# A change to a kernel

A Trainium2 kernel in raw Bass. Each change is traced through the code before it is run; then its result is given, and at the end why.

## The inputs

From the reference program:

~~~python
D_MODEL = 1024
BATCH = 1
SEQ = 256
DEPTH = 2
N_MIXERS = 2
N_DIFF = (DEPTH + 1) // 2
N_RET = DEPTH // 2
DA_HEADS = 8
DA_HEAD_DIM = 64
DA_V_DIM = 2 * DA_HEAD_DIM
Q_BLOCK = 128
RET_HEADS = 4
RET_DK = 256
RET_DV = 512
RET_CHUNK = 128
N_EXPERTS = 64
TOP_K = 8
N_GROUPS = 8
TOPK_GROUPS = 4
EXPERT_FF = 256
SHARED_FF = 256
ROUTED_SCALE = 2.5
DISPATCH_BLOCK = 128
EPS = 1e-6
kernel_name = "hybrid_diffattn_retnet_moe_adaln"
_drawn_inputs = setup_inputs
def setup_inputs(seed: int = 0) -> dict:
    key = jax.random.key(seed)
    ks = jax.random.split(key, 25)
    D, F, SF, E = D_MODEL, EXPERT_FF, SHARED_FF, N_EXPERTS
    nrm = lambda k, shape, s: jax.random.normal(k, shape, jnp.float32) * s
    gain = lambda k, shape: 1.0 + 0.02 * jax.random.normal(k, shape, jnp.float32)
    ret_in = 2 * RET_HEADS * RET_DK + 2 * RET_HEADS * RET_DV
    return {
        "x": nrm(ks[0], (BATCH, SEQ, D), 1.0),
        "c": nrm(ks[1], (BATCH, D), 1.0),
        "norm_mix": gain(ks[2], (DEPTH, D)),
        "norm_ffn": gain(ks[3], (DEPTH, D)),
        "ada_w": nrm(ks[4], (DEPTH, D, 6 * D), 0.5 * D ** -0.5),
        "ada_b": nrm(ks[5], (DEPTH, 6 * D), 0.02),
        "da_w_in": nrm(ks[6], (N_DIFF, D, 6 * DA_HEADS * DA_HEAD_DIM), D ** -0.5),
        "da_w_out": nrm(ks[7], (N_DIFF, DA_HEADS * DA_V_DIM, D), (DA_HEADS * DA_V_DIM) ** -0.5),
        "da_lq1": nrm(ks[8], (N_DIFF, DA_HEAD_DIM), 0.1),
        "da_lk1": nrm(ks[9], (N_DIFF, DA_HEAD_DIM), 0.1),
        "da_lq2": nrm(ks[10], (N_DIFF, DA_HEAD_DIM), 0.1),
        "da_lk2": nrm(ks[11], (N_DIFF, DA_HEAD_DIM), 0.1),
        "da_subln": gain(ks[12], (N_DIFF, DA_V_DIM)),
        "ret_w_in": nrm(ks[13], (N_RET, D, ret_in), D ** -0.5),
        "ret_w_out": nrm(ks[14], (N_RET, RET_HEADS * RET_DV, D), (RET_HEADS * RET_DV) ** -0.5),
        "ret_gn": gain(ks[15], (N_RET, RET_HEADS * RET_DV)),
        "router_w": nrm(ks[16], (DEPTH, D, E), D ** -0.5),
        "router_b": nrm(ks[17], (DEPTH, E), 0.01),
        "exp_w1": nrm(ks[18], (DEPTH, E, D, F), D ** -0.5),
        "exp_w3": nrm(ks[19], (DEPTH, E, D, F), D ** -0.5),
        "exp_w2": nrm(ks[20], (DEPTH, E, F, D), F ** -0.5),
        "sh_w1": nrm(ks[21], (DEPTH, D, SF), D ** -0.5),
        "sh_w3": nrm(ks[22], (DEPTH, D, SF), D ** -0.5),
        "sh_w2": nrm(ks[23], (DEPTH, SF, D), SF ** -0.5),
        "final_norm": gain(ks[24], (D,)),
    }
def setup_inputs(seed=0):
    import zlib
    import numpy as np
    out = dict(_drawn_inputs(seed))
    spreads = {}
    factors = {'da_lk1': 4.382, 'da_lq2': 4.776, 'ret_gn': 6.727, 'final_norm': 2.847}
    for name, (base, spread) in spreads.items():
        noise = np.random.default_rng([zlib.crc32(name.encode()), seed]).standard_normal(out[name].shape)
        drawn = base * np.exp(spread * noise) if base else spread * noise
        out[name] = __import__('jax').numpy.asarray(drawn.astype(out[name].dtype))
    for name, factor in factors.items():
        out[name] = (out[name] * factor).astype(out[name].dtype)
    return out
~~~

## The kernel

This version passes the check below. Parts that the changes do not touch are left out, as marked.

~~~python
import math
from contextlib import ExitStack
import concourse.bass as bass
from concourse import mybir
F32 = mybir.dt.float32
BF16 = mybir.dt.bfloat16
F32R = mybir.dt.float32r
I32 = mybir.dt.int32
ALU = mybir.AluOpType
ACT = mybir.ActivationFunctionType
AX_X = mybir.AxisListType.X
P = 128
# ... lines 13 to 18 left out
GROUPS, TOPG, TOPK = 8, 4, 8
ROUTED_SCALE = 2.5
# ... lines 21 to 41 left out
def trunk(nc, x, c, norm_mix, norm_ffn, ada_w, ada_b, da_w_in, da_w_out, da_lq1, da_lk1, da_lq2, da_lk2,
          da_subln, ret_w_in, ret_w_out, ret_gn, router_w, router_b, exp_w1, exp_w3, exp_w2,
          sh_w1, sh_w3, sh_w2, final_norm, out):
    _, T, D = x.shape
    TC, KD = T // P, D // P
    E = router_w.shape[2]
# ... lines 48 to 52 left out
    DEPTH = 2
    DA_ITEMS = 2 * DA_HEADS
    order, MOE0 = plan_stream()
    where = {key: n for n, key in enumerate(order) if key[0] != "pad"}
    loads = [sum(1 for m in range(n % RING, n + 1, RING) if order[m][0] != "pad") for n in range(len(order))]
    assert all(MOE0[l] % 2 == 0 for l in range(DEPTH))
    with ExitStack() as ctx:
# ... lines 60 to 65 left out
        def sem(name):
            return ctx.enter_context(nc.semaphore(name))
        ring, ring_r = zip(*(sb2(f"ring{i}", 2 * TW) for i in range(RING // 2)))
        X = sb("X", [P, TC, D])
# ... lines 70 to 76 left out
        arena, arena_r = sb2("arena", 12288)
        ident = sb("ident", [P, P])
        upper = sb("upper", [P, P], BF16)
        ones = sb("ones", [P, P], BF16)
# ... lines 81 to 87 left out
        expert_id = sb("expert_id", [E, 2], BF16)
        before = sb("before", [P, GROUPS, GROUPS])
# ... lines 90 to 94 left out
        lexp = sb("lexp", [P, 2])
# ... lines 96 to 99 left out
        rw = sb("rw", [P, KD, DEPTH * E])
        rb = sb("rb", [P, DEPTH, E])
# ... lines 102 to 107 stand in the diff
        mod_dram = nc.dram_tensor("mod_dram", [DEPTH, 6, D], F32, kind="Internal").ap()
        mrow0 = arena[:, 6144:6656].rearrange("p (s n) -> p s n", s=2)
# ... lines 110 to 139 left out
        def high_of(key):
            kind, l, i = key
            return first_high[i] if (kind, l) == ("mix_in", 1) and i < 3 else high[kind, l][i % 2]
        rw_hi = arena_r[:, 8192:9216].rearrange("p (k m) -> p k m", k=KD)
        rw_lo = arena_r[:, 9216:10240].rearrange("p (k m) -> p k m", k=KD)
        da_junk = mods[:, 5 * D + 256:5 * D + 512].rearrange("p (b d) -> p b d", b=2)
        ret_junk = cb.rearrange("p k m -> p (k m)").bitcast(BF16)
        parts = arena[:, 0:3072].bitcast(BF16).rearrange("p (c r d) -> p c r d", c=TC, r=3)
        xg = arena[:, 8832:9856].rearrange("p (k n) -> p k n", k=KD)
        y = arena_r[:, 3072:5120].rearrange("p (r d) -> p r d", r=2)
        S = arena_r[:, 5120:5376]
        Pg = arena[:, 5376:5504].bitcast(BF16).rearrange("p (c n) -> p c n", c=TC)
        sg = arena[:, 5760:6272]
        eh = arena[:, 6272:6528].rearrange("p (b n) -> p b n", b=2)
        ehT = arena[:, 6528:6784].rearrange("p (b n) -> p b n", b=2)
        marks = arena[:, 10210:10212]
# ... lines 156 to 161 left out
        at_rank = arena[0:E, 5632:5664].bitcast(BF16)
        key_own = arena[0:E, 5664:5665]
# ... lines 164 to 172 stand in the diff
        shT = arena[:, 6784:7296].rearrange("p (b t) -> p b t", b=2)
        score = arena[:, 7296:7424].rearrange("p (c e) -> p c e", c=TC)
        choice = arena[:, 7424:7552].rearrange("p (c e) -> p c e", c=TC)
        masked = arena[:, 7552:7680].rearrange("p (c e) -> p c e", c=TC)
        chosen = arena[:, 7680:7808].rearrange("p (c e) -> p c e", c=TC)
# ... lines 178 to 183 left out
        wsum = arena[:, 8240:8242]
        winv = arena[:, 8242:8244]
        mb = arena[:, 8244:8308].bitcast(BF16).rearrange("p (c e) -> p c e", c=TC)
        rank = arena[:, 10080:10208].rearrange("p (e c) -> p e c", c=TC)
        weight = arena[:, 8436:8564].rearrange("p (c e) -> p c e", c=TC)
# ... lines 189 to 195 left out
        landed = [sem(f"landed{i}") for i in range(RING)]
        third_in = [sem(f"third_in{t}") for t in range(6)]
# ... lines 198 to 204 stand in the diff
            sem(n) for n in ("ada_done", "bank_rows_read", "rows_ready", "row0_ready"))
        mod_T_in = [sem(f"mod_T_in{n}") for n in range(4)]
        w_hi, w_lo, rw_rounded, rw_split, oT_full, oT_hi, oT_split = (
# ... lines 208 to 215 stand in the diff
        o_meansq, o_root, o_normed, o_turned, oT_unused = (
            sem(n) for n in ("o_meansq", "o_root", "o_normed", "o_turned", "oT_ready"))
        o_sumsq = sem("o_sumsq")
        lam_sums, lam_exp = sem("lam_sums"), sem("lam_exp")
        decay_arg, decay_exp, decay_ready = sem("decay_arg"), sem("decay_exp"), sem("decay_ready")
        out_done, first_rows_out, x_new = sem("out_done"), sem("first_rows_out"), sem("x_new")
        part_hi, rest_ready, part_mid, parts_ready = (sem(n) for n in ("part_hi", "rest_ready", "part_mid", "parts_ready"))
        scoresT_ready, weights_ready = sem("scoresT_ready"), sem("weights_ready")
        logits_done, scores_ready, chosen_ready, ranks_done, route_ready = (
            sem(n) for n in ("logits_done", "scores_ready", "chosen_ready", "ranks_done", "route_ready"))
        at_rank_ready, experts_placed, limits_ready = (sem(n) for n in ("at_rank_ready", "experts_placed", "limits_ready"))
        sh_up, sh_silu, sh_ready, sh_down = (sem(n) for n in ("sh_up", "sh_silu", "sh_ready", "sh_down"))
        U = [{n: sem(f"{n}{l}") for n in (
# ... lines 229 to 248 left out
        def slot(n):
            return ring[n % RING // 2][:, (n % 2) * TW:(n % 2 + 1) * TW]
        def slot_r(n):
            return ring_r[n % RING // 2][:, (n % 2) * TW:(n % 2 + 1) * TW]
# ... lines 253 to 259 left out
        for i in range(3, 12):
            turns.append(("proj", i))
            if i % 3 < 2:
                turns.append(("ada", 2 * (i // 3) - 2 + i % 3))
        turns += [("ada", k) for k in range(6, 9)]
        proj0_bank = {i: banks[7 * (n % 2)] for n, (kind, i) in enumerate(turns) if kind == "proj"}
        proj1_bank = {i: banks[3 + (i % 4 if i < 16 else (i + 1) % 2)] for i in range(24)}
        ada_bank = {k: banks[7 * (n % 2)] for n, (kind, k) in enumerate(turns) if kind == "ada"}
        ada_bank[9] = banks[4]
        split = [("mix_in", 0, i) for i in range(12)] + [("mix_out", 0, i) for i in range(4)] + [("shared", 0, i) for i in range(2)]
        split += [("mix_in", 1, i) for i in range(24)] + [("mix_out", 1, i) for i in range(8)] + [("shared", 1, i) for i in range(2)]
        def parts_of(key):
# ... lines 272 to 346 left out
        def _(pool):
            steps = [0]
            def step(ins):
                ins.then_inc(pool_step, 1)
                steps[0] += 1
                pool.wait_ge(pool_step, steps[0])
# ... lines 353 to 357 left out
            for q in range(4):
                pool.dma_start(brow0[32 * q:32 * q + 1, :, :],
# ... lines 360 to 367 stand in the diff
            nc.gpsimd.memset(ones[:, :], 1.0)
            nc.gpsimd.tensor_copy(ident16[:, :], ident[:, :])
            step(nc.gpsimd.iota(dist[:, :], pattern=[[-1, T]], base=T - P, channel_multiplier=1,
                                allow_small_or_imprecise_dtypes=True))
            step(nc.gpsimd.affine_select(out=dist[:, :], in_=dist[:, :], compare_op=ALU.is_ge, fill=FAR, base=T - P,
                                         pattern=[[-1, T]], channel_multiplier=1))
# ... lines 374 to 390 left out
            for e, key in enumerate((4 * FIRST, 3 * FIRST, -FIRST, -2 * FIRST, 2 * FIRST, FIRST)):
                step(nc.gpsimd.affine_select(out=key_row[:, :], in_=key_row[:, :], compare_op=ALU.not_equal, fill=key, base=-e,
                                             pattern=[[1, E]], channel_multiplier=0))
# ... lines 394 to 402 stand in the diff
                for q in range(4):
                    pool.dma_start(mod_dram[l, first:first + count].rearrange("s (q n) -> q s n", q=4)[q:q + 1],
                                   rows[32 * q:32 * q + 1, :, :]).then_inc(rows_stored, 16)
# ... lines 406 to 428 left out
            for hd in range(RET_HEADS):
                ins = nc.gpsimd.affine_select(out=decay[:, hd, :], in_=decay[:, hd, :], compare_op=ALU.is_ge, fill=0.0,
                                              base=0, pattern=[[1, T]], channel_multiplier=-1)
# ... lines 432 to 439 left out
            for l in range(DEPTH):
                pool.dma_start(rw[:, :, E * l:E * (l + 1)], router_w[l].rearrange("(p k) e -> p k e", k=KD)).then_inc(late_consts_in, 16)
                pool.dma_start(rb[:, l, :], router_b[l:l + 1, :].broadcast_to([P, E])).then_inc(late_consts_in, 16)
            pool.dma_start(gn[:, :], ret_gn.rearrange("a (c p) -> p (a c)", p=P), allow_slow_non_contiguous=True
                           ).then_inc(late_consts_in, 16)
            store_rows(0, 5, 1, 10)
            pool.wait_ge(rows_stored, 192)
# ... lines 447 to 458 stand in the diff
                                   ).then_inc(last_gain, 16)
# ... lines 460 to 498 left out
        def _(act):
# ... lines 500 to 502 left out
            nc.scalar.activation(cs[:, :], cT[:, :], ACT.Silu).then_inc(c_silu, 1)
            def release(k):
                act.sem_inc(tiles_used, k)
            norms = [0]
            def load_root_table():
# ... lines 508 to 514 stand in the diff
                        act.wait_ge(x_in, 16)
                    else:
                        act.wait_ge(x_new, TC * (n - 1) + tc + 1)
                    nc.scalar.activation(h[:, tc, :], X[:, tc, :], ACT.Square, accum_out=ss[:, tc:tc + 1]
                                         ).then_inc(sumsq, 1)
                act.wait_ge(meansq, n + 1)
                nc.scalar.activation(rs[:, 0:TC], ss[:, 0:TC], ACT.Sqrt).then_inc(root, 1)
# ... lines 522 to 529 stand in the diff
                        ins = nc.scalar.activation(hT_full[:, k, :], banks[m][:, T * kk:T * kk + T], ACT.Identity,
# ... lines 531 to 542 stand in the diff
                    nc.scalar.copy(high_of(key), slot(where[key])).then_inc(w_hi, 1)
            norm_stats()
            for hd in range(RET_HEADS):
                log_g = math.log1p(-(2.0 ** (-5.0 - hd)))
                act.wait_ge(decay_arg, hd + 1)
                nc.scalar.activation(decay[:, hd, :], decay[:, hd, :], ACT.Exp, scale=log_g).then_inc(decay_exp, 1)
# ... lines 549 to 551 left out
            proj = [0]
            def evict_proj(dst, func=None):
                act.wait_ge(proj_done, proj[0] + 1)
                bank = proj0_bank[proj[0]] if proj[0] < 12 else proj1_bank[proj[0] - 12]
                src = bank[:, :].rearrange("p (m t) -> p m t", m=2)
                if func is None:
                    nc.scalar.copy(dst, src).then_inc(proj_out, 1)
# ... lines 559 to 562 left out
            def mixer_out(l, i):
# ... lines 564 to 583 stand in the diff
                act.wait_ge(sh_down, l + 1)
                release(MOE0[l] - where["shared", l, 2])
# ... lines 586 to 702 left out
            nc.scalar.activation(last_heads(rs), last_heads(ss), ACT.Sqrt).then_inc(o_root, 1)
# ... lines 704 to 716 stand in the diff
                elif i < 8:
# ... lines 718 to 756 left out
            for i in range(2):
                mixer_out(1, i)
# ... lines 759 to 768 stand in the diff
        def _(pe):
            def ada(l, s, bank):
# ... lines 771 to 778 left out
                ins.then_inc(ada_done, 1)
# ... lines 780 to 796 stand in the diff
                                           skip_group_check=True)
                return ins
            def w_there(*key):
                pe.wait_ge(w_lo, split.index(key) + 1)
            hTs = (hT_hi, hT_lo)
            proj = [0]
# ... lines 803 to 808 stand in the diff
                        a, b = [w[:, k, P * m:P * m + P] for w in ws], [x[:, k, :] for x in hTs]
                    ins = product(bank[:, 256 * m:256 * m + 256], a, b, k == 0, k == KD - 1)
                return ins
            def project(l, i, token_major):
                w_there("mix_in", l, i)
                if proj[0] >= 16:
                    pe.wait_ge(proj_out, proj[0] - 3)
                bank = banks[3 + proj[0] % 4]
                project_half(l, i, 0, bank, token_major)
                project_half(l, i, 1, bank, token_major).then_inc(proj_done, 1)
                proj[0] += 1
            def mix_out(l, i, tiles, src):
# ... lines 821 to 840 left out
            def moe(l):
                if l == 0:
# ... lines 843 to 851 stand in the diff
                for i in range(2):
                    if i == 0:
                        pe.wait_ge(scoresT_ready, l + 1)
                        for tc in range(TC):
                            ins = nc.tensor.transpose(banks[2][:, T + P * tc:T + P * tc + P], scoreT[:, P * tc:P * tc + P],
                                                      ident[:, :])
# ... lines 858 to 884 stand in the diff
                for tc in range(TC):
# ... lines 886 to 990 left out
                pe.wait_ge(u["bank0_read"], total + 1)
                pe.wait_ge(u["bank1_read"], total + 1)
                combine(0, last=True).then_inc(routed_done, 1)
# ... lines 994 to 1001 stand in the diff
                for k in range(KD):
# ... lines 1003 to 1037 left out
            def attend(n):
                hd, qb = n // 2, n % 2
                pe.wait_ge(aT_ready, n + 1)
                pe.wait_ge(proj_out, 3 * (n // 4) + 3)
                for kb in range(1 + qb):
# ... lines 1043 to 1049 stand in the diff
            first_half(2)
            scores(0)
# ... lines 1052 to 1101 left out
            for i in range(4):
                mix_out(0, i, 4, da_oT_of)
                if i == 0:
                    pe.wait_ge(o_normed, 2)
# ... lines 1106 to 1112 stand in the diff
                i = 16 + j
                if m == 0:
# ... lines 1115 to 1188 left out
        def _(dve):
            steps = [0]
            def step(ins):
                ins.then_inc(dve_step, 1)
                steps[0] += 1
                dve.wait_ge(dve_step, steps[0])
            dve.wait_ge(c_silu, 1)
            nc.vector.tensor_copy(cb[:, :, :], cs[:, :].unsqueeze(2).to_broadcast([P, KD, 32])).then_inc(cb_ready, 1)
            norms = [0]
            def norm_root(last=False):
                n = norms[0]
                dve.wait_ge(sumsq, TC * (n + 1))
# ... lines 1201 to 1216 stand in the diff
                        ins = nc.vector.tensor_scalar(hT_full[:, k, :], banks[m][:, T * kk:T * kk + T],
# ... lines 1218 to 1231 stand in the diff
                    for hf in range(NH):
                        ins = nc.vector.tensor_tensor(h[:, tc, 512 * hf:512 * hf + 512], banks[4 + NH * tc + hf][:, :],
# ... lines 1234 to 1249 stand in the diff
                dve.wait_ge(late_consts_in, 16 * 5)
                step(nc.vector.tensor_copy(score, banks[2][:, T:2 * T].rearrange("p (c l e) -> p c l e", c=TC, l=DEPTH)[:, :, l, :]))
# ... lines 1252 to 1274 left out
                for tc in range(TC):
                    ins = nc.vector.match_replace(chosen[:, tc, :], top8[:, tc, :], masked[:, tc, :], -3e38)
# ... lines 1277 to 1292 stand in the diff
                nc.vector.scalar_tensor_tensor(out=key_own, in0=banks[3][0:E, 3 * E:3 * E + 1], scalar=float(E), in1=key_col[:, :],
                                               op0=ALU.mult, op1=ALU.add)
# ... lines 1295 to 1297 left out
                step(nc.vector.tensor_scalar(above, keys, key_own, None, ALU.is_gt))
                step(nc.vector.tensor_reduce(rank_own, above, AX_X, ALU.add))
# ... lines 1300 to 1311 stand in the diff
                pairs = count_at.rearrange("a (q j) -> a j q", j=2)
                step(nc.vector.tensor_tensor(cmax, pairs[:, 0, :], pairs[:, 1, :], ALU.max))
                dve.wait_ge(limits_ready, l + 1)
# ... lines 1315 to 1320 stand in the diff
                nc.vector.tensor_tensor(wparts[:, :, :, 2], wrest, wparts[:, :, :, 1], ALU.subtract).then_inc(weights_ready, 1)
                dve.wait_ge(route_ready, l + 1)
# ... lines 1323 to 1378 left out
            def later_rows(k):
# ... lines 1380 to 1386 left out
                nc.vector.tensor_tensor(row, ada_bank[k][:, 0:256], row, ALU.add).then_inc(bank_rows_read, 1)
                dve.wait_ge(bank_rows_read, k + 1)
                if sec % 3 == 1:
                    gain = nrowA[:, 0, :] if l == 0 else nrowB[:, sec // 3, :]
                    nc.vector.scalar_tensor_tensor(out=row, in0=row, scalar=1.0, in1=gain,
# ... lines 1392 to 1398 stand in the diff
            nc.vector.tensor_reduce(lsum[:, :], lprod, AX_X, ALU.add).then_inc(lam_sums, 1)
            nc.vector.tensor_scalar(subs[:, :], subg[:, :], 1.0 - LAM_INIT, None, ALU.mult)
# ... lines 1401 to 1490 left out
            low_part("mix_out", 0, 1)
# ... lines 1492 to 1501 stand in the diff
                if hd >= 1:
# ... lines 1503 to 1505 left out
                nc.vector.scalar_tensor_tensor(out=ret_s[:, T:T + P], in0=banks[0][:, T:T + P], scalar=RET_DK ** -0.5,
                                               in1=decay[:, hd, 0:P], op0=ALU.mult, op1=ALU.mult).then_inc(s_ready, 1)
# ... lines 1508 to 1515 left out
            def low_yT(hd):
# ... lines 1517 to 1523 stand in the diff
            low_part("mix_in", 1, 17)
# ... lines 1525 to 1550 left out
            low_part("mix_out", 1, 3)
# ... lines 1552 to 1557 stand in the diff
            norm_root(last=True)
            dve.wait_ge(last_gain, 16)
            for tc in range(TC):
                nc.vector.scalar_tensor_tensor(out=h[:, tc, :], in0=X[:, tc, :], scalar=rs[:, tc:tc + 1], in1=gains[:, 4, :],
                                               op0=ALU.mult, op1=ALU.mult).then_inc(h_ready, 1)
# ... lines 1563 to 1584 left out
~~~

## The check

Each version is built for the chip and then run in the instruction-level simulator with its race detector on. The run must end, and the outputs must be finite and agree with the reference within bounds. A version can fail by a data race, a semaphore race, a deadlock, NaN or inf, wrong values, a read of memory that it has not written, or a refusal by the build. The simulator fills memory that was never written with NaN and refuses most reads of bytes that still belong to an earlier tile.

## Change 1, to the kernel above

~~~diff
--- before.py
+++ after.py
@@ -102,6 +102,7 @@
         soft = sb("soft", [P, 3, 2 * DA_HEADS, 2])
         decay = sb("decay", [P, RET_HEADS, T])
         ret_s = sb("ret_s", [P, T + P])
+        diag = ret_s[:, 0:TC * P].rearrange("p (c t) -> p c t", c=TC)
         ss = sb("ss", [P, 16])
         rs = sb("rs", [P, 16])
         banks = [ctx.enter_context(nc.psum_tensor(f"bank{i}", [P, 512], F32)) for i in range(8)]
@@ -164,9 +165,9 @@
         rank_own = arena[0:E, 5665:5666]
         count_own = arena[0:E, 5666:5667].bitcast(BF16)
         expert_at = arena[0:1, 5504:5568].bitcast(I32)
-        limits = arena[0:1, 10240:10464].rearrange("a (i y m) -> a i y m", y=2, m=7)
-        limits_row = arena[0:1, 10240:10464].rearrange("a (q m) -> a q m", m=7)
-        over = arena[0:1, 10464:10688].rearrange("a (q m) -> a q m", m=7)
+        limits = arena[0:1, 7808:8032].rearrange("a (i y m) -> a i y m", y=2, m=7)
+        limits_row = arena[0:1, 7808:8032].rearrange("a (q m) -> a q m", m=7)
+        over = arena[0:1, 7552:7776].rearrange("a (q m) -> a q m", m=7)
         wrest = arena[:, 7808:7936].rearrange("p (c e) -> p c e", c=TC)
         scoreT = arena[:, 6784:7040]
         w_slot = arena[:, 10208:10209]
@@ -198,7 +199,7 @@
         tiles_used = sem("tiles_used")
         c_in, consts_in, late_consts_in, x_in = sem("c_in"), sem("consts_in"), sem("late_consts_in"), sem("x_in")
         rows0_in, rowsA_in, rowsB_in = sem("rows0_in"), sem("rowsA_in"), sem("rowsB_in")
-        pool_consts, pool_step = sem("pool_consts"), sem("pool_step")
+        pool_consts, pool_step, ident_ready = sem("pool_consts"), sem("pool_step"), sem("ident_ready")
         rows_zero = sem("rows_zero")
         c_silu, cb_ready = sem("c_silu"), sem("cb_ready")
         ada_done, bank_rows_read, rows_ready, row0_ready = (
@@ -208,8 +209,8 @@
             sem(n) for n in ("w_hi", "w_lo", "rw_rounded", "rw_split", "oT_full", "oT_hi", "oT_split"))
         rows0_turned, rows_stored = sem("rows0_turned"), sem("rows_stored")
         gates_in, gate1_in, last_gain = sem("gates_in"), sem("gate1_in"), sem("last_gain")
-        sumsq, meansq, root, h_ready, h_turned, hT_act, hT_dve, hT_rounded, hT_split = (
-            sem(n) for n in ("sumsq", "meansq", "root", "h_ready", "h_turned", "hT_act", "hT_dve", "hT_rounded", "hT_split"))
+        sumsq, meansq, root, diag_ready, h_ready, h_turned, hT_act, hT_dve, hT_rounded, hT_split = (
+            sem(n) for n in ("sumsq", "meansq", "root", "diag_ready", "h_ready", "h_turned", "hT_act", "hT_dve", "hT_rounded", "hT_split"))
         proj_done, proj_out = sem("proj_done"), sem("proj_out")
         scored, s_ready, exp_done, a_ready, a_turned, aT_ready, pv_done, o_ready = (
             sem(n) for n in ("scored", "s_ready", "exp_done", "a_ready", "a_turned", "aT_ready", "pv_done", "o_ready"))
@@ -360,8 +361,9 @@
                                ada_b[0:1].rearrange("a (s q n) -> q a s n", s=6, q=4)[q, :, 0:2]).then_inc(rows0_in, 16)
                 pool.dma_start(nrow0[32 * q:32 * q + 1, 0, :], norm_mix[0:1, 256 * q:256 * (q + 1)]).then_inc(rows0_in, 16)
             step(nc.gpsimd.memset(ident[:, :], 0.0))
-            step(nc.gpsimd.affine_select(out=ident[:, :], in_=ident[:, :], compare_op=ALU.not_equal, fill=1.0, base=0,
-                                         pattern=[[-1, P]], channel_multiplier=1))
+            nc.gpsimd.affine_select(out=ident[:, :], in_=ident[:, :], compare_op=ALU.not_equal, fill=1.0, base=0,
+                                    pattern=[[-1, P]], channel_multiplier=1).then_inc(ident_ready, 1)
+            pool.wait_ge(ident_ready, 1)
             step(nc.gpsimd.memset(upper[:, :], 1.0))
             step(nc.gpsimd.affine_select(out=upper[:, :], in_=upper[:, :], compare_op=ALU.is_gt, fill=0.0, base=0,
                                          pattern=[[1, P]], channel_multiplier=-1))
@@ -394,9 +396,8 @@
                 step(nc.gpsimd.affine_select(out=key_col[:, :], in_=key_col[:, :], compare_op=ALU.not_equal, fill=key, base=-e,
                                              pattern=[[0, 1]], channel_multiplier=1))
             step(nc.gpsimd.memset(before[:, :, :], 1.0))
-            step(nc.gpsimd.affine_select(out=before[:, :, :], in_=before[:, :, :], compare_op=ALU.is_gt, fill=0.0, base=0,
-                                         pattern=[[1, GROUPS], [-1, GROUPS]], channel_multiplier=0))
-            nc.gpsimd.memset(ret_s[:, :], 0.0).then_inc(pool_consts, 1)
+            nc.gpsimd.affine_select(out=before[:, :, :], in_=before[:, :, :], compare_op=ALU.is_gt, fill=0.0, base=0,
+                                    pattern=[[1, GROUPS], [-1, GROUPS]], channel_multiplier=0).then_inc(pool_consts, 1)
             def store_rows(l, first, count, ready):
                 pool.wait_ge(rows_ready, ready)
                 rows = browB[:, first:first + count, :] if l == 1 else row5 if first == 5 else browA[:, first - 2:first - 2 + count, :]
@@ -447,12 +448,11 @@
             spread(0, 5, gates_in)
             for l in range(DEPTH):
                 u = U[l]
-                pool.wait_ge(sh_up, l + 1)
+                pool.wait_ge(chosen_ready, l + 1)
                 nc.gpsimd.iota(limits[:, :, 0, :], pattern=[[0, STEPS], [SLOTS, 7]], base=SLOTS, channel_multiplier=0,
                                allow_small_or_imprecise_dtypes=True)
                 nc.gpsimd.iota(limits[:, :, 1, :], pattern=[[0, STEPS], [SLOTS // 2, 7]], base=SLOTS // 2, channel_multiplier=0,
                                allow_small_or_imprecise_dtypes=True).then_inc(limits_ready, 1)
-                nc.gpsimd.memset(y.bitcast(F32), 0.0).then_inc(u["bank0_read"], 1)
                 if l == 1:
                     pool.wait_ge(x_new, 6)
                     pool.dma_start(gains[:, 4, :], final_norm.rearrange("(a d) -> a d", a=1).broadcast_to([P, D])
@@ -508,7 +508,7 @@
                 nc.scalar.activation(lexp[:, 0:1], ident[:, 0:1], ACT.Sqrt)
             def norm_stats():
                 n = norms[0]
-                if n >= 2:
+                if n in (2, 4):
                     load_root_table()
                 for tc in range(TC):
                     if n == 0:
@@ -522,8 +522,8 @@
                 norms[0] += 1
             def evict_hT():
                 n = norms[0] - 1
-                act.wait_ge(mod_T_in[n], 1 if n == 0 else 16)
-                for m in (0, 2):
+                by_act, by_dve = ((0, 2, 3), (1,)) if n == 0 else ((0, 2), (1, 3))
+                def evict(m):
                     act.wait_ge(h_turned, 4 * n + m + 1)
                     for kk in range(2):
                         k = 2 * m + kk
@@ -531,12 +531,21 @@
                                                    scale=mod_T[:, n // 2, 3 * (n % 2) + 1, k:k + 1],
                                                    bias=mod_T[:, n // 2, 3 * (n % 2), k:k + 1])
                     ins.then_inc(hT_act, 1)
-                for m in range(4):
-                    if m % 2 == 0:
-                        act.wait_ge(hT_act, 2 * n + m // 2 + 1)
+                def round_high(m):
+                    if m in by_act:
+                        act.wait_ge(hT_act, (2 * n + 1 if n else 0) + by_act.index(m) + 1)
                     else:
-                        act.wait_ge(hT_dve, 2 * n + m // 2 + 1)
+                        act.wait_ge(hT_dve, (2 * n - 1 if n else 0) + by_dve.index(m) + 1)
                     nc.scalar.copy(hT_hi[:, 2 * m:2 * m + 2, :], hT_full[:, 2 * m:2 * m + 2, :]).then_inc(hT_rounded, 1)
+                act.wait_ge(mod_T_in[n], 1 if n == 0 else 16)
+                evict(0)
+                round_high(0)
+                evict(2)
+                round_high(1)
+                if n == 0:
+                    evict(3)
+                round_high(2)
+                round_high(3)
             def round_w(*key):
                 if key in split:
                     arrived(act, where[key])
@@ -564,20 +573,32 @@
                 act.wait_ge(out_done, (0 if l == 0 else 4) + i + 1)
                 release(1)
                 round_w("mix_out", l, i + 2)
+            def round_rw(l):
+                act.wait_ge(late_consts_in, 16 * 5)
+                act.wait_ge(rows_stored, 128)
+                nc.scalar.copy(rw_hi, rw[:, :, :]).then_inc(rw_rounded, 1)
             def moe(l):
+                if l == 1:
+                    load_root_table()
                 round_w("shared", l, 0)
                 norm_stats()
-                act.wait_ge(late_consts_in, 16 * 5)
-                nc.scalar.copy(rw_hi, rw[:, :, :]).then_inc(rw_rounded, 1)
+                round_w("shared", l, 1)
+                nc.scalar.activation(lexp[:, 0:1], ident[:, 0:1], ACT.Sigmoid)
                 if l == 0:
                     release_ada(9)
                 evict_hT()
-                round_w("shared", l, 1)
-                nc.scalar.copy(parts[:, :, 0, :], h).then_inc(part_hi, 1)
+                def part_high(tc):
+                    nc.scalar.activation(parts[:, tc, 0, :].rearrange("t (k p) -> t k p", k=KD),
+                                         X[:, tc, :].rearrange("t (p k) -> t k p", k=KD), ACT.Copy, scale=rs[:, tc:tc + 1]
+                                         ).then_inc(part_hi, 1)
+                part_high(0)
                 act.wait_ge(logits_done, l + 1)
                 nc.scalar.activation(scoreT, banks[2][:, 0:T], ACT.Sigmoid).then_inc(scoresT_ready, 1)
-                act.wait_ge(rest_ready, l + 1)
-                nc.scalar.copy(parts[:, :, 1, :], h).then_inc(part_mid, 1)
+                part_high(1)
+                nc.scalar.activation(lexp[:, 0:1], ident[:, 0:1], ACT.Silu)
+                for tc in range(TC):
+                    act.wait_ge(rest_ready, TC * l + tc + 1)
+                    nc.scalar.copy(parts[:, tc, 1, :], h[:, tc, :]).then_inc(part_mid, 1)
                 act.wait_ge(sh_up, l + 1)
                 nc.scalar.activation(sg, banks[0][:, :], ACT.Silu).then_inc(sh_silu, 1)
                 release(2)
@@ -704,13 +725,15 @@
             mixer_out(0, 0)
             evict_oT(3)
             round_oT(3)
-            for i in range(1, 4):
+            mixer_out(0, 1)
+            round_rw(0)
+            for i in range(2, 4):
                 mixer_out(0, i)
             moe(0)
             round_w("mix_in", 1, 0)
             norm_stats()
+            round_w("mix_in", 1, 1)
             evict_hT()
-            round_w("mix_in", 1, 1)
             def evict_proj1(i):
                 if i < 4:
                     evict_proj(qT[:, 2 * i:2 * i + 2, :])
@@ -759,10 +782,12 @@
             round_yT(3)
             for i in range(2, 8):
                 mixer_out(1, i)
+                if i == 5:
+                    round_rw(1)
             moe(1)
             norm_stats()
             for tc in range(TC):
-                act.wait_ge(h_ready, 2 * 4 + tc + 1)
+                act.wait_ge(h_ready, tc + 1)
                 act.dma_start(out[0, P * tc:P * (tc + 1), :], h[:, tc, :]).then_inc(written, 16)
             act.wait_ge(written, 16 * TC)
         @block.tensor
@@ -780,17 +805,18 @@
             norms = [0]
             def turn_h():
                 for tc in range(TC):
-                    pe.wait_ge(h_ready, TC * norms[0] + tc + 1)
+                    pe.wait_ge(diag_ready, TC * norms[0] + tc + 1)
                     for m in range(4):
                         for kk in range(2):
-                            ins = nc.tensor.transpose(
-                                banks[m][:, T * kk + P * tc:T * kk + P * tc + P],
-                                h[:, tc, P * (2 * m + kk):P * (2 * m + kk + 1)], ident[:, :])
+                            ins = nc.tensor.matmul(banks[m][:, T * kk + P * tc:T * kk + P * tc + P],
+                                                   X[:, tc, :].rearrange("t (p k) -> t k p", k=KD)[:, 2 * m + kk, :],
+                                                   diag[:, tc, :], start=True, stop=True)
                         if tc == TC - 1:
                             ins.then_inc(h_turned, 1)
                 norms[0] += 1
-            def hT_there():
-                pe.wait_ge(hT_split, 4 * norms[0])
+            def hT_there(k):
+                if k % 2 == 0:
+                    pe.wait_ge(hT_split, 4 * (norms[0] - 1) + k // 2 + 1)
             def product(out, a, b, first, last):
                 for i, (x1, x2) in enumerate(((0, 0), (0, 1), (1, 0))):
                     ins = nc.tensor.matmul(out, a[x1], b[x2], start=(first and i == 0), stop=(last and i == 2),
@@ -803,6 +829,8 @@
             def project_half(l, i, m, bank, token_major):
                 ws = parts_of(("mix_in", l, i))
                 for k in range(KD):
+                    if i == 0 and m == 0:
+                        hT_there(k)
                     if token_major:
                         a, b = [x[:, k, P * m:P * m + P] for x in hTs], [w[:, k, :] for w in ws]
                     else:
@@ -843,9 +871,9 @@
                     pe.wait_ge(x_new, 1)
                     ada(*LATER[9], ada_bank[9][:, 0:256])
                 turn_h()
-                hT_there()
                 pe.wait_ge(rw_split, l + 1)
                 for k in range(KD):
+                    hT_there(k)
                     ins = product(banks[2][:, 0:T], (rw_hi[:, k, :], rw_lo[:, k, :]), [x[:, k, :] for x in hTs],
                                   k == 0, k == KD - 1)
                 ins.then_inc(logits_done, 1)
@@ -858,27 +886,28 @@
                         ins.then_inc(scores_ready, 1)
                     w_there("shared", l, i)
                     ws = [w.rearrange("p k (m b) -> p k b m", b=2) for w in parts_of(("shared", l, i))]
+                    if i == 1:
+                        pe.wait_ge(chosen_ready, l + 1)
+                        nc.tensor.matmul(banks[3][:, 0:E], upper[:, :], mb[:, 0, :], start=True, stop=True)
+                        nc.tensor.matmul(banks[3][:, E:2 * E], ones[:, :], mb[:, 0, :], start=True, stop=False)
+                        nc.tensor.matmul(banks[3][:, E:2 * E], upper[:, :], mb[:, 1, :], start=False, stop=True)
+                        for tc in range(TC):
+                            nc.tensor.matmul(banks[3][0:E, 2 * E:3 * E], ones[:, 0:E], mb[:, tc, :],
+                                             start=(tc == 0), stop=(tc == TC - 1))
+                        for tc in range(TC):
+                            ins = nc.tensor.matmul(banks[3][0:E, 3 * E:3 * E + 1], mb[:, tc, :], ones[:, 0:1],
+                                                   start=(tc == 0), stop=(tc == TC - 1))
+                        ins.then_inc(ranks_done, 1)
                     for b in range(2):
                         if i == 1 and b == 1:
-                            pe.wait_ge(chosen_ready, l + 1)
-                            nc.tensor.matmul(banks[3][:, 0:E], upper[:, :], mb[:, 0, :], start=True, stop=True)
-                            nc.tensor.matmul(banks[3][:, E:2 * E], ones[:, :], mb[:, 0, :], start=True, stop=False)
-                            nc.tensor.matmul(banks[3][:, E:2 * E], upper[:, :], mb[:, 1, :], start=False, stop=True)
-                            for tc in range(TC):
-                                nc.tensor.matmul(banks[3][0:E, 2 * E:3 * E], ones[:, 0:E], mb[:, tc, :],
-                                                 start=(tc == 0), stop=(tc == TC - 1))
-                            for tc in range(TC):
-                                ins = nc.tensor.matmul(banks[3][0:E, 3 * E:3 * E + 1], mb[:, tc, :], ones[:, 0:1],
-                                                       start=(tc == 0), stop=(tc == TC - 1))
-                            ins.then_inc(ranks_done, 1)
+                            pe.wait_ge(at_rank_ready, l + 1)
+                            nc.tensor.matmul(banks[3][0:1, 4 * E:5 * E], expert_id[:, 0:1], at_rank, start=True, stop=True)
+                            nc.tensor.matmul(banks[3][0:1, 5 * E:6 * E], count_own[:, 0:1], at_rank, start=True, stop=True
+                                             ).then_inc(experts_placed, 1)
                         for k in range(KD):
                             ins = product(banks[i][:, 256 * b:256 * b + 256], [w[:, k, b, :] for w in ws],
                                           [x[:, k, :] for x in hTs], k == 0, k == KD - 1)
                 ins.then_inc(sh_up, 1)
-                pe.wait_ge(at_rank_ready, l + 1)
-                nc.tensor.matmul(banks[3][0:1, 4 * E:5 * E], expert_id[:, 0:1], at_rank, start=True, stop=True)
-                nc.tensor.matmul(banks[3][0:1, 5 * E:6 * E], count_own[:, 0:1], at_rank, start=True, stop=True
-                                 ).then_inc(experts_placed, 1)
                 pe.wait_ge(sh_ready, l + 1)
                 arrived(pe, where["shared", l, 2])
                 w = tile_out(where["shared", l, 2])
@@ -994,8 +1023,8 @@
                 combine(1, last=True).then_inc(routed_done, 1)
             pe.wait_ge(cb_ready, 1)
             ada(0, 0, banks[4][:, 0:256])
+            turn_h()
             pe.wait_ge(pool_consts, 1)
-            turn_h()
             ada(0, 1, banks[4][:, 256:512])
             pe.wait_ge(row0_ready, 2)
             for s in range(2):
@@ -1043,7 +1072,6 @@
                     ins = nc.tensor.matmul(banks[5 + n % 2][:, T:T + P], da_aT[:, n % 2, kb, :], da_v[:, kb, P * hd:P * hd + P],
                                            start=(kb == 0), stop=(kb == qb))
                 ins.then_inc(pv_done, 1)
-            hT_there()
             for i in range(2):
                 first_half(i)
                 second_half(i)
@@ -1106,7 +1134,6 @@
                     turn_o(3)
             moe(0)
             turn_h()
-            hT_there()
             for i in range(16):
                 project(1, i, token_major=(i >= 8))
             def gate_half(j, m):
@@ -1201,16 +1228,19 @@
                 nc.vector.tensor_scalar(ss[:, 0:TC], ss[:, 0:TC], 1.0 / D, EPS, ALU.mult, ALU.add).then_inc(meansq, 1)
                 dve.wait_ge(root, n + 1)
                 step(nc.vector.reciprocal(rs[:, 0:TC], rs[:, 0:TC]))
+                if n == 0:
+                    dve.wait_ge(ident_ready, 1)
                 if not last:
                     for tc in range(TC):
-                        nc.vector.tensor_scalar(h[:, tc, :].rearrange("t (k p) -> t k p", k=KD),
-                                                X[:, tc, :].rearrange("t (p k) -> t k p", k=KD), rs[:, tc:tc + 1], None, ALU.mult
-                                                ).then_inc(h_ready, 1)
+                        nc.vector.tensor_scalar(diag[:, tc, :], ident[:, :], rs[:, tc:tc + 1], None, ALU.mult).then_inc(diag_ready, 1)
                 norms[0] += 1
+            def low_part(*key):
+                dve.wait_ge(w_hi, split.index(key) + 1)
+                nc.vector.tensor_tensor(slot_r(where[key]), slot(where[key]),
+                                        high_of(key), ALU.subtract).then_inc(w_lo, 1)
             def evict_hT():
                 n = norms[0] - 1
-                dve.wait_ge(mod_T_in[n], 1 if n == 0 else 16)
-                for m in (1, 3):
+                def evict(m):
                     dve.wait_ge(h_turned, 4 * n + m + 1)
                     for kk in range(2):
                         k = 2 * m + kk
@@ -1218,14 +1248,19 @@
                                                       mod_T[:, n // 2, 3 * (n % 2) + 1, k:k + 1],
                                                       mod_T[:, n // 2, 3 * (n % 2), k:k + 1], ALU.mult, ALU.add)
                     ins.then_inc(hT_dve, 1)
-                for m in range(4):
+                def low(m):
                     dve.wait_ge(hT_rounded, 4 * n + m + 1)
                     nc.vector.tensor_tensor(hT_lo[:, 2 * m:2 * m + 2, :], hT_full[:, 2 * m:2 * m + 2, :],
                                             hT_hi[:, 2 * m:2 * m + 2, :], ALU.subtract).then_inc(hT_split, 1)
-            def low_part(*key):
-                dve.wait_ge(w_hi, split.index(key) + 1)
-                nc.vector.tensor_tensor(slot_r(where[key]), slot(where[key]),
-                                        high_of(key), ALU.subtract).then_inc(w_lo, 1)
+                dve.wait_ge(mod_T_in[n], 1 if n == 0 else 16)
+                evict(1)
+                if n == 0:
+                    low_part("mix_in", 0, 0)
+                low(0)
+                if n > 0:
+                    evict(3)
+                for m in range(1, 4):
+                    low(m)
             def update_x(gate, done):
                 for tc in range(TC):
                     dve.wait_ge(*done[tc])
@@ -1234,16 +1269,23 @@
                                                       gains[:, gate, 512 * hf:512 * hf + 512], ALU.mult)
                     step(ins)
                     ins = nc.vector.tensor_tensor(X[:, tc, :], X[:, tc, :], h[:, tc, :], ALU.add).then_inc(x_new, 1)
+            def split_rw(l):
+                dve.wait_ge(rw_rounded, l + 1)
+                nc.vector.tensor_tensor(rw_lo, rw[:, :, :], rw_hi, ALU.subtract).then_inc(rw_split, 1)
             def moe(l):
                 norm_root()
-                dve.wait_ge(rw_rounded, l + 1)
-                nc.vector.tensor_tensor(rw_lo, rw[:, :, :], rw_hi, ALU.subtract).then_inc(rw_split, 1)
+                low_part("shared", l, 0)
                 evict_hT()
-                low_part("shared", l, 0)
-                dve.wait_ge(h_turned, 4 * norms[0])
-                dve.wait_ge(part_hi, l + 1)
-                nc.vector.tensor_tensor(h, h, parts[:, :, 0, :], ALU.subtract).then_inc(rest_ready, 1)
                 low_part("shared", l, 1)
+                def rest_part(tc):
+                    dve.wait_ge(part_hi, TC * l + tc + 1)
+                    nc.vector.scalar_tensor_tensor(out=h[:, tc, :].rearrange("t (k p) -> t k p", k=KD),
+                                                   in0=X[:, tc, :].rearrange("t (p k) -> t k p", k=KD), scalar=rs[:, tc:tc + 1],
+                                                   in1=parts[:, tc, 0, :].rearrange("t (k p) -> t k p", k=KD),
+                                                   op0=ALU.mult, op1=ALU.subtract).then_inc(rest_ready, 1)
+                def low_rest_part(tc):
+                    dve.wait_ge(part_mid, TC * l + tc + 1)
+                    return nc.vector.tensor_tensor(parts[:, tc, 2, :], h[:, tc, :], parts[:, tc, 1, :], ALU.subtract)
                 if l == 0:
                     later_rows(9)
                 dve.wait_ge(scores_ready, l + 1)
@@ -1277,16 +1319,6 @@
                 step(ins)
                 step(nc.vector.tensor_tensor(chosen, chosen, masked, ALU.not_equal))
                 nc.vector.tensor_copy(mb, chosen).then_inc(chosen_ready, 1)
-                step(nc.vector.tensor_tensor(masked, score, chosen, ALU.mult))
-                step(nc.vector.tensor_reduce(wsum, masked, AX_X, ALU.add))
-                step(nc.vector.reciprocal(winv, wsum))
-                for tc in range(TC):
-                    ins = nc.vector.tensor_scalar(weight[:, tc, :], masked[:, tc, :], winv[:, tc:tc + 1], ROUTED_SCALE,
-                                                  ALU.mult, ALU.mult)
-                step(ins)
-                u = U[l]
-                dve.wait_ge(part_mid, l + 1)
-                nc.vector.tensor_tensor(parts[:, :, 2, :], h, parts[:, :, 1, :], ALU.subtract).then_inc(parts_ready, 1)
                 dve.wait_ge(ranks_done, l + 1)
                 nc.vector.scalar_tensor_tensor(out=choice, in0=banks[3][:, 0:TC * E].rearrange("p (c e) -> p c e", c=TC),
                                                scalar=1.0, in1=chosen, op0=ALU.add, op1=ALU.mult)
@@ -1300,12 +1332,18 @@
                 nc.vector.tensor_scalar(at_rank, rank_at.rearrange("e i m -> e (i m)"), rank_own, None, ALU.is_equal
                                         ).then_inc(at_rank_ready, 1)
                 nc.vector.tensor_scalar(rank.rearrange("p e c -> p c e"), choice, -1.0, None, ALU.add)
+                u = U[l]
                 nc.vector.memset(S.bitcast(F32), 0.0).then_inc(u["S_ready"], 1)
                 nc.vector.memset(w_slot, 0.0).then_inc(u["S_turned"], 1)
-                nc.vector.memset(marks, 0.0).then_inc(u["bank1_read"], 1)
-                dve.wait_ge(sh_silu, l + 1)
-                nc.vector.tensor_tensor(shT, sg.rearrange("p (b t) -> p b t", b=2),
-                                        banks[1][:, :].rearrange("p (b t) -> p b t", b=2), ALU.mult).then_inc(sh_ready, 1)
+                nc.vector.memset(marks[:, 0:1], 0.0).then_inc(u["bank0_read"], 1)
+                nc.vector.memset(marks[:, 1:2], 0.0).then_inc(u["bank1_read"], 1)
+                step(nc.vector.tensor_tensor(masked, score, chosen, ALU.mult))
+                step(nc.vector.tensor_reduce(wsum, masked, AX_X, ALU.add))
+                step(nc.vector.reciprocal(winv, wsum))
+                for tc in range(TC):
+                    ins = nc.vector.tensor_scalar(weight[:, tc, :], masked[:, tc, :], winv[:, tc:tc + 1], ROUTED_SCALE,
+                                                  ALU.mult, ALU.mult)
+                step(ins)
                 dve.wait_ge(experts_placed, l + 1)
                 nc.vector.tensor_copy(expert_at, banks[3][0:1, 4 * E:5 * E])
                 step(nc.vector.tensor_copy(count_at, banks[3][0:1, 5 * E:6 * E]))
@@ -1315,6 +1353,13 @@
                 step(nc.vector.tensor_tensor(over, cmax.unsqueeze(2).to_broadcast([1, PAIRS, 7]), limits_row, ALU.is_gt))
                 step(nc.vector.tensor_reduce(npf, over, AX_X, ALU.add))
                 nc.vector.tensor_scalar(npass, npf, 1.0, None, ALU.add).then_inc(route_ready, 1)
+                rest_part(0)
+                rest_part(1)
+                dve.wait_ge(sh_silu, l + 1)
+                nc.vector.tensor_tensor(shT, sg.rearrange("p (b t) -> p b t", b=2),
+                                        banks[1][:, :].rearrange("p (b t) -> p b t", b=2), ALU.mult).then_inc(sh_ready, 1)
+                low_rest_part(0)
+                low_rest_part(1).then_inc(parts_ready, 1)
                 step(nc.vector.tensor_copy(wparts[:, :, :, 0], weight))
                 step(nc.vector.tensor_tensor(wrest, weight, wparts[:, :, :, 0], ALU.subtract))
                 step(nc.vector.tensor_copy(wparts[:, :, :, 1], wrest))
@@ -1392,7 +1437,6 @@
                                                    op0=ALU.add, op1=ALU.mult).then_inc(rows_ready, 1)
                 else:
                     dve.sem_inc(rows_ready, 1)
-            low_part("mix_in", 0, 0)
             low_part("mix_in", 0, 1)
             dve.wait_ge(consts_in, 16 * 5)
             step(nc.vector.tensor_tensor(lprod, lvec[:, 0:4:2, :], lvec[:, 1:4:2, :], ALU.mult))
@@ -1492,10 +1536,12 @@
             low_oT(3)
             low_part("mix_out", 0, 2)
             low_part("mix_out", 0, 3)
+            split_rw(0)
             dve.wait_ge(gates_in, 16)
             update_x(2, ((first_rows_out, 1), (out_done, 4)))
             moe(0)
             norm_root()
+            low_part("mix_in", 1, 0)
             evict_hT()
             def mask_ret(hd):
                 dve.wait_ge(scored, DA_ITEMS + hd + 1)
@@ -1517,7 +1563,7 @@
                 dve.wait_ge(oT_hi, 4 + hd + 1)
                 full, low = [x[1][:, 1024 * hd:1024 * hd + 1024].rearrange("p (c d) -> p c d", c=2) for x in (oT_full_at, oT_lo)]
                 nc.vector.tensor_tensor(low, full, ret_yT[:, :, hd, :], ALU.subtract).then_inc(oT_split, 1)
-            for i in range(17):
+            for i in range(1, 17):
                 low_part("mix_in", 1, i)
             dve.wait_ge(decay_ready, 1)
             mask_ret(0)
@@ -1552,6 +1598,7 @@
             low_yT(3)
             for i in range(4, 8):
                 low_part("mix_out", 1, i)
+            split_rw(1)
             dve.wait_ge(gate1_in, 16)
             update_x(2, ((first_rows_out, 2), (out_done, 12)))
             moe(1)
~~~

### Trace

1. The hunks, in order.
 - `diag` is a view of `ret_s[:, 0:256]`.
 - `limits`, `limits_row` move to arena 7808:8032 and `over` to 7552:7776.
 - `ident_ready` and `diag_ready` are new semaphores.
 - Pool signals `ident_ready`, drops the memset of `ret_s`, puts `pool_consts` on the `before` select, waits `chosen_ready` before `limits`, and drops the memset of `y`.
 - ACT loads tables at other points, interleaves `evict` and `round_high`, splits `part_high` by `tc`, and moves the router rounding to `round_rw`.
 - PE turns X with a matmul by `diag`, waits for `hT_split` per pair of k, and moves the rank and placement matmuls.
 - DVE writes `diag` instead of `h`, interleaves `evict` and `low`, adds `split_rw`, reorders routing, and takes over `bank0_read`.

2. Turning. Out is `X[:, tc]^T @ diag`, so element [p, t] is X[t, p·8+k]·rs[t], as the old transpose of the reordered h gave. The operands are an SBUF stationary [128,128], stepped by 8, and an SBUF moving [128,128]; the output is 128 fp32 columns of one bank with start=True. Two `tc` pieces and two `kk` pieces share bank m, each start/stop in one matmul, so a second first_mm clearing bits harms nothing. The operands are legal.

3. Who writes `diag` and X before PE reads? DVE writes `diag[:, tc, :]` then increments `diag_ready`; at n=0 it waits `dve.wait_ge(ident_ready, 1)`. X at n=0 came by `x_in`, which ACT waited for before `sumsq`, and DVE waited `sumsq`. PE waits `TC * norms[0] + tc + 1`: 1, 2 at n=0; 3, 4 at n=1; 7, 8 at n=3. Moving `pool_consts` after `turn_h()` leaves no PE read of `ident` there. Closed by the `diag_ready` wait.

4. Does `diag` collide with `ret_s` of the retention? n=2 precedes `mask_ret(0)` on the DVE, whose scores come after PE's turns. At n=3 the retention products precede the out_done 12 that DVE waits for in `update_x`. The full write of `ret_s[:, 0:T]` by `mask_ret` is in left-out lines; the second part, `ret_s[:, T:T + P]`, is written in shown lines. No fault shows.

5. Counts of the evictions. n=0: ACT does m 0, 2, 3, so hT_act ends at 3; DVE does m 1, so hT_dve ends at 1. n=1: base `2 * n + 1` = 3 and m=0 needs 4, m=2 needs 5; the DVE base `2 * n - 1` = 1 and m=1 needs 2, m=3 needs 3. n=3: bases 7 and 5. They agree. `h_ready` now rises only in the tail, and ACT waits `tc + 1`: 1, 2. It agrees.

6. Deadlock of the interleaving? ACT at n=1: evict(0), round_high(0), evict(2), round_high(1) after DVE evict(1), round_high(2), round_high(3) after DVE evict(3). DVE: evict(1), low(0) after hT_rounded 5, evict(3), low(1..3). ACT round_high(0) needs nothing of low. No cycle.

7. The per-k wait. `hT_there(k)` waits `4 * (norms[0] - 1) + k // 2 + 1`. In `moe(0)`, norms[0] is 2 after `turn_h()`, so k=0 waits for hT_split 5. Before, PE waited for all, 8. Which bank does it then write? `product(banks[2][:, 0:T], ...)` with first = `k == 0`, thus start=True. Bank 2 is also where `turn_h` left the transposed m=2, columns 0:512, and ACT `evict(2)` reads `banks[m][:, T * kk:T * kk + T]` there.

8. Is `evict(2)` ordered before that write? hT_split reaches 5 on DVE `low(0)`, which waits hT_rounded 4·1+0+1 = 5. That increment is on ACT's `round_high(0)`, which stands before `evict(2)` in ACT's program. So the wait covers ACT only up to round_high(0). PE's other wait, `rw_split, l + 1`, comes from `split_rw(0)`, which stands before `moe(0)` on DVE. w_there for `shared` comes after the logits. Nothing on the printed path between `turn_h()` and the first product names evict(2).

9. Time of it: after round_high(0), ACT starts two 256-column activations from bank 2, while DVE does one 512-element low(0) and PE starts k=0. PE's k=0 writes columns 0:256, which is exactly the kk=0 slice (k=4 of hT_full) that ACT is reading. Write after read is unordered, and the PSUM page of the Trainium skill says that a TensorE write beside a ScalarE read in one bank and quadrant raises a collision. The old full wait had ordered this, since round_high(2) followed evict(2) and hT_split 8 followed that.

10. Same question at the other `hT_there` places. Layer 0, n=0: banks of `first_half(0)` come from turns partly left out; `proj0_bank` is 0 or 7. Bank 0 is evicted before round_high(0), and bank 7 is not a turn bank, so no fault either way there.

11. Layer 1, n=2: `project(1, 0)` uses `banks[3 + proj[0] % 4]`; proj1_bank gives banks[3] for i=0. `project_half` k=0 waits hT_split 4·2+1 = 9, after DVE `low(0)`. But DVE at n>0 runs evict(1), low(0), `evict(3)`: bank 3 is still read by evict(3) after the count 9. `w_there("mix_in", 1, 0)` no longer helps, because `low_part("mix_in", 1, 0)` now stands before `evict_hT()`. A second unordered pair, of the same kind.

12. Remaining places. `over` (7552:7776) covers `masked` and most of `chosen`, whose last DVE uses come before it on the same queue, with a `step` after the weights. `limits` waits for chosen_ready; `wrest` on 7808:7936 is written after `over` has been computed. `h` in rest_part is read by ACT after `rest_ready` TC·l+tc+1 and by DVE after `part_mid`: ordered. `rw_hi` waits for rows_stored 128 and late_consts_in 80, which are met. What reads `y` before its first write lies in left-out lines, so the dropped memset is not settled here.

13. Weighing: the moe(0) logits write into bank 2 against ACT's evict(2) comes first and no printed semaphore orders it; the bank 3 pair in layer 1 follows later. Wrong logits could result, but the race detector should report the pair before any output is compared. The forecast is a data race in PSUM.

Verdict before the run: it fails with a data race (chance of passing: 5 in 100).

### Result

The version failed with a data race.

~~~text
PsumBankConflict: PSUM bank conflict (core 0): PE WRITE(bank2) and the earlier Activation READ(bank2) both use PSUM bank 2, partitions 0-31, and nothing orders them: the earlier instruction is Activation instruction #136 and engine PE is only synchronized with Activation instructions through #134.
Prior Instruction I-1925 : ACT Activation out=[dt.float32@mods_set+1280:[[6144, 128], [1, 256]]] in=[dt.float32@bank2_set+256:[[512, 128], [1, 256]], dt.float32@mod_T_set+29:[[96, 128], [1, 1]], dt.float32@mod_T_set+37:[[96, 128], [1, 1]], 0] func=ActivationFunctionType.Identity  update:S[hT_act]++1
Current Instruction I-3863 :  PE Matmult wait:S[hT_split]>=5 out=[dt.float32@bank2_set:[[512, 128], [1, 256]]] in=[dt.float32r@HH_r_set+2048:[[4096, 128], [1, 256]], dt.float32r@arena_r_set+8192:[[12288, 128], [1, 128]]] start_tensor_calc=True stop_tensor_calc=False tile_size=(128, 128) tile_position=(0, 0) 
~~~

## Trying a fix

Steps 8 and 9 found it: Activation #136 is the kk=1 half of `evict(2)`, writing k=5 of `hT_full`. PE's `hT_split` 5 covers #134, `round_high(0)`. Step 11's bank 3 pair needs `hT_dve` 5; the logits need `hT_act` 5, then 9.

~~~diff
--- before.py
+++ after.py
@@ -872,4 +872,5 @@
                     ada(*LATER[9], ada_bank[9][:, 0:256])
                 turn_h()
+                pe.wait_ge(hT_act, 4 * l + 5)
                 pe.wait_ge(rw_split, l + 1)
                 for k in range(KD):
@@ -1135,4 +1136,5 @@
             moe(0)
             turn_h()
+            pe.wait_ge(hT_dve, 5)
             for i in range(16):
                 project(1, i, token_major=(i >= 8))
~~~

`hT_act` ends at 3, 5, 7, 9 and `hT_dve` at 1, 3, 5, 7, so each new wait covers the last eviction of its bank. The evictions need only turns already issued, so no cycle arises. The remaining risk is a hidden fault: the dropped memsets of `y` and `ret_s`, or the moved `limits` and `over`, over left-out lines. A pass is more likely than not. Chance of passing: 77 in 100.

The patched version passed the check.

The pass bears out the `hT_act` wait; the `hT_dve` wait's fault was never shown alone. The patch cures the pair by ordering it, giving up the overlap of the k=0 and k=1 logit products with `evict(2)`. The forecast's "need only turns already issued" is false: `mod_T_in` and, before `evict(3)`, `hT_rounded` are waited for too; still no cycle. The patched version was not run on a chip.

## Why change 1 failed

The rule is order by PSUM bank and quadrant, not by address, as the PSUM page of the Trainium skill puts it; that page measured collisions even at disjoint columns, with wrong data. Before the change, the full `hT_there()` protected both banks as a side effect of waiting for the operands. A chip is harmed if the accesses overlap in time.

The trace in hindsight. The forecast of a data race in PSUM was right, and steps 7 and 8 decided it. Step 9 followed the kk=0 read; the run named the kk=1 read, which is equally unordered.

Step 11's second pair holds on recount: 4·(3−1)+0+1 = 9 comes from `low(0)`, before DVE's `evict(3)` reads bank 3. No run showed it, as the first check stopped earlier and the patched version waits there.

Steps 4, 10 and 12 leaned on left-out lines. The pass settles the dropped memsets of `y` and `ret_s` for the simulator only.

To carry over. When one wait for a whole eviction is split into per-piece waits, check for each consumer that the waits before its first write to a PSUM bank and quadrant also cover every eviction still reading there, not only the operands it reads.
